# A change to a kernel

A Trainium2 kernel in raw Bass. Each change is traced through the code before it is run; then its result is given, and at the end why.

## The inputs

From the reference program:

~~~python
D_MODEL = 1024
BATCH = 1
SEQ = 1024
DEPTH = 2
GRID_W = 64
CTX_LEN = 256
N_MIXERS = 2
D_RNN = 1024
RG_HEADS = 8
RG_BLOCK = D_RNN // RG_HEADS
RG_CONV = 4
RG_C = 8.0
POOL_WINDOWS = (2, 4, 8, 16)
N_POOL_GROUPS = len(POOL_WINDOWS)
POOL_GROUP = D_MODEL // N_POOL_GROUPS
D_FF = 3 * D_MODEL
FFN_CONV = 3
N_MOD = 6
N_RG_LAYERS = (DEPTH + 1) // 2
N_POOL_LAYERS = DEPTH // 2
EPS = 1e-6
kernel_name = "hybrid_rglru_pool_dit_trunk"
_drawn_inputs = setup_inputs
def setup_inputs(seed: int = 0) -> dict:
    key = jax.random.key(seed)
    ks = iter(jax.random.split(key, 32))
    f32 = jnp.float32
    def nrm(shape, scale):
        return jax.random.normal(next(ks), shape, f32) * scale
    a0 = jax.random.uniform(next(ks), (N_RG_LAYERS, 2, D_RNN), f32, 0.9, 0.999)
    return {
        "x": nrm((BATCH, SEQ, D_MODEL), 1.0),
        "c": nrm((BATCH, D_MODEL), 1.0),
        "ctx": nrm((BATCH, CTX_LEN, D_MODEL), 1.0),
        "c_ctx": nrm((D_MODEL,), 1.0),
        "ada_w": nrm((DEPTH, D_MODEL, N_MOD * D_MODEL), 0.5 * D_MODEL ** -0.5),
        "ada_b": nrm((DEPTH, N_MOD * D_MODEL), 0.01),
        "norm_pre_mix": 1.0 + nrm((DEPTH, D_MODEL), 0.05),
        "norm_post_mix": 1.0 + nrm((DEPTH, D_MODEL), 0.05),
        "norm_pre_ffn": 1.0 + nrm((DEPTH, D_MODEL), 0.05),
        "norm_post_ffn": 1.0 + nrm((DEPTH, D_MODEL), 0.05),
        "rg_w_in": nrm((N_RG_LAYERS, D_MODEL, 2 * D_RNN), D_MODEL ** -0.5),
        "rg_conv_w": nrm((N_RG_LAYERS, RG_CONV, D_RNN), RG_CONV ** -0.5),
        "rg_conv_b": nrm((N_RG_LAYERS, D_RNN), 0.01),
        "rg_gate_a_w": nrm((N_RG_LAYERS, 2, RG_HEADS, RG_BLOCK, RG_BLOCK), RG_BLOCK ** -0.5),
        "rg_gate_a_b": nrm((N_RG_LAYERS, 2, D_RNN), 0.01),
        "rg_gate_x_w": nrm((N_RG_LAYERS, 2, RG_HEADS, RG_BLOCK, RG_BLOCK), RG_BLOCK ** -0.5),
        "rg_gate_x_b": nrm((N_RG_LAYERS, 2, D_RNN), 0.01),
        "rg_lambda": jnp.log(a0) - jnp.log1p(-a0),
        "rg_w_out": nrm((N_RG_LAYERS, D_RNN, D_MODEL), D_RNN ** -0.5),
        "pool_w": nrm((N_POOL_LAYERS, N_POOL_GROUPS, POOL_GROUP, POOL_GROUP), POOL_GROUP ** -0.5),
        "pool_b": nrm((N_POOL_LAYERS, D_MODEL), 0.01),
        "pool_scale": 1.0 + nrm((N_POOL_LAYERS, D_MODEL), 0.1),
        "ffn_w_up": nrm((DEPTH, D_MODEL, 2 * D_FF), D_MODEL ** -0.5),
        "ffn_conv_w": nrm((DEPTH, FFN_CONV, D_FF), FFN_CONV ** -0.5),
        "ffn_conv_b": nrm((DEPTH, D_FF), 0.01),
        "ffn_w_down": nrm((DEPTH, D_FF, D_MODEL), D_FF ** -0.5),
    }
def setup_inputs(seed=0):
    import zlib
    import numpy as np
    out = dict(_drawn_inputs(seed))
    spreads = {}
    factors = {'ctx': 4.244,
     'norm_post_mix': 2.679,
     'norm_post_ffn': 2.917,
     'rg_conv_b': 6.093,
     'rg_gate_a_b': 39.289,
     'rg_gate_x_b': 23.543,
     'pool_b': 8.0,
     'ffn_conv_b': 8.0}
    for name, (base, spread) in spreads.items():
        noise = np.random.default_rng([zlib.crc32(name.encode()), seed]).standard_normal(out[name].shape)
        drawn = base * np.exp(spread * noise) if base else spread * noise
        out[name] = __import__('jax').numpy.asarray(drawn.astype(out[name].dtype))
    for name, factor in factors.items():
        out[name] = (out[name] * factor).astype(out[name].dtype)
    return out
~~~

## The kernel

This version passes the check below. Parts that the changes do not touch are left out, as marked.

~~~python
from contextlib import ExitStack
import concourse.bass as bass
from concourse import mybir
P = 128
D = 1024
T = 1024
NC_ = 256
KT = D // P
HF = 512
NH = 8
FJ = 3 * D // P
GW = 64
GR = T // GW
# ... lines 14 to 28 left out
N_FFN = (NH + 4, NH + 4 + FJ + 1)
# ... lines 30 to 35 left out
def build_trunk(nc, xT, ctxT, params, ada, wA, wB, wC, gatew, poolcnt, ident_in, outT):
    with ExitStack() as top:
        def sb(name, shape, dt=F32, scope=top):
            return scope.enter_context(nc.sbuf_tensor(name, shape, dt))
        def sem(name):
            return top.enter_context(nc.semaphore(name))
        Y = sb("Y", [P, KT, T])
# ... lines 43 to 46 left out
        S = [sb(f"S{i}", [P, T]) for i in range(2)]
# ... lines 48 to 74 left out
        H_hi, H_lo = overlay(("H_hi", [P, KT, T], F32R), ("H_lo", [P, KT, T], F32R))
        ada_first, ctx_x, ctx_sq, diag_c = overlay(
            ("ada_first", [P, ADA0, D]), ("ctx_x", [P, KT, NC_]), ("ctx_sq", [P, KT, NC_]), ("diag_c", [P, 2, P]))
        rec, u, RA0, Hc_hi, Hc_lo, RA1, IB0, IB1, TH0, TH1, gw = overlay(
# ... lines 79 to 88 left out
        acc = (acc0, acc1)
# ... lines 90 to 93 left out
        ps = top.enter_context(nc.psum_tensor("ps", [P, 8, 512], F32))
        AB01, AB23, AB45, AB67 = (ps[:, b:b + 2, :] for b in (0, 2, 4, 6))
        par_full, ctx_full, const_full = sem("par_full"), sem("ctx_full"), sem("const_full")
        x_full = [sem(f"x_full{q}") for q in range(4)]
        res_full = [sem(f"res_full{q}") for q in range(4)]
        ada_first_full = [sem(f"ada_first_full{q}") for q in range(4)]
        e_full = [sem(f"ada_full{i}") for i in range(2)]
        raw_full = {s: sem(f"raw_full_{s}") for s in slots}
        w_hi = {s: sem(f"w_hi_{s}") for s in slots}
        w_ready = {s: sem(f"w_ready_{s}") for s in slots}
        unit_done = {s: sem(f"unit_done_{s}") for s in "AB"}
        gw_full, gate_done, gate_evac = sem("gw_full"), sem("gate_done"), sem("gate_evac")
        memset_done, zeros_ready = sem("memset_done"), sem("zeros_ready")
        silu_done, softplus_step, lam_ready = sem("silu_done"), sem("softplus_step"), sem("lam_ready")
        e_mul, red_made = sem("ada_mul"), sem("ada_red_made")
        ada_out, ada_added, coef_ready = sem("ada_out"), sem("ada_added"), sem("coef_ready")
        sq_made, sum_even, sum_odd = sem("sq_made"), sem("sum_even"), sem("sum_odd")
        ssq_done, rms_made, rstd_made = sem("ssq_done"), sem("rms_made"), sem("rstd_made")
        diag_made, rb_done = sem("diag_made"), sem("rb_done")
        csq_made, cssq_done, crms_made = sem("ctx_sq_made"), sem("ctx_ssq_done"), sem("ctx_rms_made")
        crstd_made, cdiag_made, crb_done = sem("ctx_rstd_made"), sem("ctx_diag_made"), sem("ctx_rb_done")
        cscaled, caffine, chi, hc_ready = sem("ctx_scaled"), sem("ctx_affine"), sem("ctx_hi"), sem("ctx_h_ready")
        x_scaled, affine_made, h_hi = sem("x_scaled"), sem("affine_made"), sem("h_hi")
        h_ready = (sem("h_ready_even"), sem("h_ready_odd"))
        y_scaled, y_evac = sem("y_scaled"), sem("y_evac")
        x_new = (sem("x_new_even"), sem("x_new_odd"))
        rec_evac, conv_step, u_made = sem("rec_evac"), sem("conv_step"), sem("u_made")
        g_made, tanh_made, exp_made, sqrt_made = sem("g_made"), sem("tanh_made"), sem("exp_made"), sem("sqrt_made")
        mult_made, iu_made, b_made = sem("mult_made"), sem("iu_made"), sem("b_made")
        scan_ctx, scan_done, ysum_made, gy_made = sem("scan_ctx"), sem("scan_done"), sem("ysum_made"), sem("gy_made")
        u_evac, tap_done, conv_a, conv_done = sem("u_evac"), sem("tap_done"), sem("conv_a"), sem("conv_done")
        gelu_done, f_mul, f_hi, f_ready = sem("gelu_done"), sem("f_mul"), sem("f_hi"), sem("f_ready")
        d_done, d_added = sem("d_done"), sem("d_added")
        pads_ready, tile_affine = sem("pads_ready"), sem("tile_affine")
        col_loaded = {e: sem(f"col_loaded_{e}") for e in "vp"}
        pool_step = {e: sem(f"pool_step_{e}") for e in "vp"}
        diff_made = {e: sem(f"diff_made_{e}") for e in "vp"}
        diff_hi, diff_ready = {e: sem(f"diff_hi_{e}") for e in "vp"}, {e: sem(f"diff_ready_{e}") for e in "vp"}
        cnt_full = {e: sem(f"cnt_full_{e}") for e in "vp"}
        pool_mm, out_done = sem("pool_mm"), sem("out_done")
# ... lines 134 to 137 left out
        def flat(banks):
            return banks.rearrange("p a b -> p (a b)")
        def hs(h):
            return slice(h * HF, h * HF + HF)
        H_BASE = {0: 0, 1: 16, 2: 24, 4: 40}
        FILL = {0: 0, 1: 2, 3: 4}
        AFFINE_BASE = {0: 0, 1: 8, 3: 16}
# ... lines 145 to 152 stand in the diff
            return (2 if q in (3, 7) else 6) + h
        def wait_h(eng, fill, h, k):
            eng.wait_ge(h_ready[k % 2], H_BASE[fill] // 2 + 4 * h + k // 2 + 1)
# ... lines 156 to 162 left out
        def _(sp_):
            def load_raw(s, n):
                if not (isinstance(n, int) and n == 0):
                    sp_.wait_ge(w_ready[s], n)
                sp_.dma_start(raw[s][:], {"A": wA, "B": wB, "C": wC}[s][n]).then_inc(raw_full[s], 16)
# ... lines 168 to 176 left out
            def load_x(q, dst, full):
                sp_.dma_start(dst[:, 2 * q:2 * q + 2], xT[:, 2 * q:2 * q + 2]).then_inc(full[q], 16)
# ... lines 179 to 232 left out
            sp_.wait_ge(ssq_done, 10)
# ... lines 234 to 241 left out
            for h in range(2):
                for m in range(KT):
                    wait_new(sp_, 3, h, m)
                    sp_.dma_start(outT[:, m, hs(h)], X[:, m, hs(h)]).then_inc(out_done, 16)
            sp_.wait_ge(out_done, 16 * 2 * KT)
        @block.tensor
        def _(pe):
            def product(s, w_cols, pieces, first=True, last=True):
                for w, part in ((W_hi[s], 0), (W_hi[s], 1), (W_lo[s], 0)):
                    for out, hi, lo in pieces:
                        mm = pe.matmul(out, w[:, w_cols:w_cols + P], (hi, lo)[part],
                                       start=first and w is W_hi[s] and part == 0,
                                       stop=last and w is W_lo[s])
                return mm
            def piece(banks, hi, lo, k, h):
                return banks[:, h], hi[:, k, hs(h)], lo[:, k, hs(h)]
            def unit(s, n, banks):
                pe.wait_ge(w_ready[s], n + 1)
# ... lines 260 to 277 stand in the diff
                    mm = pe.matmul(out[:, i:i + 1], red[:, i], ones[:, 0:1], start=True, stop=True)
                mm.then_inc(ada_out, 1)
            def square_sums(q, h):
                n = 2 * q + h
                pe.wait_ge(sum_even, 3 * n + 3)
                pe.wait_ge(sum_odd, 3 * n + 3)
                for t in range(4):
                    for a in range(2):
                        c = h * HF + t * P
                        mm = pe.matmul(ps[:, ssq_bank(q, h), t:t + 1], acc[a][:, c:c + P], ones[:, 0:1],
                                       start=a == 0, stop=a == 1)
                mm.then_inc(ssq_done, 1)
            def spread(q, h):
# ... lines 291 to 301 stand in the diff
                for k in range(KT):
                    mm = pe.matmul(ps[:, 2, 2 * n:2 * n + 2], ada_first[:, n, k * P:k * P + P], silu_c[:, k],
                                   start=k == 0, stop=k == KT - 1)
# ... lines 305 to 311 stand in the diff
                for k in range(KT):
                    mm = pe.matmul(ps[:, 0, t:t + 1], ctx_sq[:, k, t * P:(t + 1) * P], ones[:, 0:1],
                                   start=k == 0, stop=k == KT - 1)
            mm.then_inc(cssq_done, 1)
            pe.wait_ge(cdiag_made, 1)
# ... lines 317 to 341 stand in the diff
                        pieces = [piece(ps[:, 1:3, :], H_hi, H_lo, k, h) for h in range(2)]
                        pieces.append((ps[:, 0, 0:NC_], Hc_hi[:, k], Hc_lo[:, k]))
                        mm = product(s, k * P, pieces, k == 0, k == KT - 1)
# ... lines 345 to 351 stand in the diff
            head(NH - 1, last=True)
            pe.wait_ge(gate_evac, 4 * NH)
            for ks in (range(KT - 1), range(KT - 1, KT)):
                for s, banks in (("A", AB01), ("B", AB23)):
                    pe.wait_ge(w_ready[s], NH + 1)
                    for k in ks:
                        wait_h(pe, 1, 0, k)
                        mm = product(s, k * P, [piece(banks, H_hi, H_lo, k, h) for h in range(2)],
                                     k == 0, k == KT - 1)
                    if KT - 1 in ks:
                        mm.then_inc(unit_done[s], 1)
            ada_columns(4 * NH, 4, ps[:, 4, 0:4])
            with pe.Fori(1, 4) as i:
                pe.wait_ge(y_evac, 2 * i - 1)
                unit("A", NH + i, AB01)
# ... lines 367 to 373 stand in the diff
                pe.wait_ge(f_ready, c + 1)
                for m in range(KT):
# ... lines 376 to 380 left out
                    elif m == 2:
# ... lines 382 to 385 left out
                    product("C", m * P, [(ps[:, b + h], F_hi[:, hs(h)], F_lo[:, hs(h)]) for h in range(2)])\
                        .then_inc(d_done, 1)
            def down_last(L):
                c = FJ * (L + 1) - 1
                pe.wait_ge(w_ready["C"], c + 1)
# ... lines 391 to 394 left out
                for h in range(2):
                    for m in range(KT):
# ... lines 397 to 399 left out
                        product("C", m * P, [(ps[:, 4 + n % 4], F_hi[:, hs(h)], F_lo[:, hs(h)])])\
                            .then_inc(d_done, 1)
            def ffn_step(L, j):
                n, c = N_FFN[L] + j, FJ * L + j
                if not (isinstance(j, int) and j == 0):
# ... lines 405 to 407 left out
                    unit("A", n, AB01)
                    down(L, j - 1)
                    pe.wait_ge(f_mul, c)
                    unit("B", n, AB23)
                if L == 0:
                    if not (isinstance(j, int) and j == 0):
# ... lines 414 to 428 stand in the diff
                pe.wait_ge(w_ready[s], N_POOL + 1)
                if p >= 2:
                    pe.wait_ge(y_evac, 8 + p - 1)
                banks = (AB01, AB23)[p % 2]
                pe.wait_ge(diff_ready[e], 2 * (g % 2) + 2)
                for k in range(2):
# ... lines 435 to 441 stand in the diff
            A = act.activation
            def round_hi(s, n):
                act.wait_ge(raw_full[s], 16 * n + 16)
                if not (isinstance(n, int) and n == 0):
                    act.wait_ge(unit_done[s], n)
                A(W_hi[s][:], raw[s][:], ACT.Copy).then_inc(w_hi[s], 1)
# ... lines 448 to 453 left out
            def square(q, h, p, src):
                n = 2 * q + h
                if p < 2:
                    dst = acc[p]
                    if q:
                        act.wait_ge(ssq_done, n - 1)
                else:
                    dst = S[p % 2]
# ... lines 462 to 467 stand in the diff
                  bias=eps[:, 0:1]).then_inc(rms_made, 1)
            def fill_h(i, L, ffn_part, h):
                for k in range(KT):
                    act.wait_ge(x_scaled, 16 * i + 8 * h + k + 1)
                    c = 48 * L + 24 * ffn_part + k
                    if k % 2 == 0:
                        A(H_hi[:, k, hs(h)], Y[:, k, hs(h)], ACT.Identity, bias=M[:, c:c + 1]).then_inc(h_hi, 1)
                    else:
                        A(Y[:, k, hs(h)], Y[:, k, hs(h)], ACT.Identity, bias=M[:, c:c + 1]).then_inc(affine_made, 1)
                        act.wait_ge(affine_made, AFFINE_BASE[i] + 4 * h + k // 2 + 1)
                        A(H_hi[:, k, hs(h)], Y[:, k, hs(h)], ACT.Copy).then_inc(h_hi, 1)
# ... lines 479 to 490 left out
            A(ctx_sq[:], ctx_x[:], ACT.Square).then_inc(csq_made, 1)
# ... lines 492 to 497 left out
            A(rms_c[:], ps[:, 0, 0:2], ACT.Sqrt, scale=1.0 / D, bias=eps[:, 0:1]).then_inc(crms_made, 1)
# ... lines 499 to 504 left out
            A(Hc_hi[:], ctx_x[:], ACT.Copy).then_inc(chi, 1)
            for h in range(2):
                fill_h(0, 0, 0, h)
            def head(hd):
                first = isinstance(hd, int) and hd == 0
                act.wait_ge(unit_done["A"], hd + 1)
                if not first:
                    act.wait_ge(u_made, hd)
# ... lines 513 to 523 stand in the diff
                        act.wait_ge(scan_done, 2 * hd - 1 + d)
# ... lines 525 to 530 stand in the diff
                        act.wait_ge(gy_made, hd)
                    A(TH[d][:], RA[d][:], ACT.Tanh, scale=s_tanh[:, bass.ds(d * NH + hd, 1)])\
                        .then_inc(tanh_made, 1)
                for d in range(2):
                    A(RA[d][:], RA[d][:], ACT.Exp, scale=s_exp[:, bass.ds(d * NH + hd, 1)]).then_inc(exp_made, 1)
# ... lines 536 to 541 stand in the diff
            with act.Fori(1, NH) as hd:
                head(hd)
            for k in range(KT):
                act.wait_ge(gy_made, k + 1)
                A(H_hi[:, k], Y[:, k], ACT.Copy).then_inc(h_hi, 1)
            for m in range(KT):
                s, n = "AB"[m % 2], NH + m // 2
                act.wait_ge(unit_done[s], n + 1)
# ... lines 550 to 568 stand in the diff
                norm_root(q + 1, 0)
                squares_x(q + 1, i, 1, range(4))
                if fill is not None:
                    fill(0)
                squares_x(q + 1, i, 1, range(4, KT))
                norm_root(q + 1, 1)
                if fill is not None:
                    fill(1)
            def fill_ffn(L, h):
                act.wait_ge(coef_ready, 2 + L)
                fill_h(1 + 2 * L, L, 1, h)
            def ffn_step(L, j):
                n, c = N_FFN[L] + j, FJ * L + j
                static = isinstance(j, int)
                last = static and n + 1 == N_AB
                act.wait_ge(unit_done["A"], n + 1)
                if not (static and c == 0):
                    act.wait_ge(conv_done, c)
                A(Ub[:, 1:T + 1], flat(AB01), ACT.Copy).then_inc(u_evac, 1)
# ... lines 588 to 592 left out
                if not last:
                    round_hi("A", n + 1)
                act.wait_ge(conv_done, c + 1)
                A(S[0][:], S[0][:], ACT.Gelu_apprx_tanh).then_inc(gelu_done, 1)
# ... lines 597 to 599 left out
                A(F_hi[:], S[1][:], ACT.Copy).then_inc(f_hi, 1)
                if not last:
                    round_hi("B", n + 1)
            def ffn(L):
# ... lines 604 to 606 left out
                ffn_step(L, FJ - 1)
                for h in range(2):
# ... lines 609 to 617 stand in the diff
                if t == 0:
                    A(dst, Y[:, k].rearrange("p (r c) -> p r c", c=GW), ACT.Identity, bias=M[:, 48 + k:49 + k])\
                        .then_inc(col_loaded[e], 1)
                else:
                    act.wait_ge(tile_affine, k + 1)
                    act.wait_ge(pool_step[e], pool_steps(e, t - 1) + 1)
                    A(dst, Y[:, k].rearrange("p (r c) -> p r c", c=GW), ACT.Copy).then_inc(col_loaded[e], 1)
# ... lines 625 to 629 left out
            for k in range(KT):
                act.wait_ge(x_scaled, 32 + 8 + k + 1)
                A(Y[:, k], Y[:, k], ACT.Identity, bias=M[:, 48 + k:49 + k]).then_inc(tile_affine, 1)
            for e in "pv":
                load_col(e, 1)
            for t in range(4):
                for e in "pv":
                    act.wait_ge(diff_made[e], t + 1)
                    k = POOL_TILES[e][t]
                    A(H_hi[:, k], Y[:, k], ACT.Copy).then_inc(diff_hi[e], 1)
                    if t + 2 < 4:
                        load_col(e, t + 2)
            for p, mt in enumerate(POOL_OUT):
                if mt in (3, 7):
                    act.wait_ge(unit_done["AB"[mt // 4]], N_POOL + 1)
                else:
                    act.wait_ge(pool_mm, sum(m not in (3, 7) for m in POOL_OUT[:p + 1]))
# ... lines 647 to 657 stand in the diff
        def pool_tile(eng, e, t):
            k = POOL_TILES[e][t]
            w = WINDOWS[k // 2]
            pad, off, colg, row, pts, cnt = {
                "p": (2, 0, col_p, row_p, (pt_p, pt_p), S[0]), "v": (8, 1, col_v, row_v, (pt0, pt1), S[1])}[e]
            n = pool_steps(e, t)
            inner = row[:, pad:pad + GR, :]
            TT = eng.tensor_tensor
# ... lines 666 to 668 left out
            src = colg
            for stage in range(window_stages(w)):
                s = 2 << stage
                lo, hi = pad - (w - s) // 2, pad + GW + (w - s) // 2
                left, right = (1, 0) if s == 2 else (s // 4, -(s // 4))
                if s == w:
                    nxt, dst = None, inner
                else:
                    nxt = pts[stage % 2][:, 0:GR * (GW + 2 * pad)].rearrange("p (r c) -> p r c", c=GW + 2 * pad)
                    dst = nxt[:, :, lo:hi]
# ... lines 679 to 683 left out
                src = nxt
            src, at = row[:].rearrange("p r c -> p (r c)"), 0
            for stage in range(window_stages(w)):
                s = 2 << stage
                lo, hi = pad - (w - s) // 2, pad + GR + (w - s) // 2
# ... lines 689 to 694 left out
                TT(nxt[:, (lo - nxt_at) * GW:(hi - nxt_at) * GW],
                   src[:, (lo - left - at) * GW:(hi - left - at) * GW],
                   src[:, (lo - right - at) * GW:(hi - right - at) * GW], ALU.add).then_inc(pool_step[e], 1)
                n += 1
                src, at = nxt, nxt_at
# ... lines 700 to 702 left out
            TT(own, own, cnt[:], ALU.mult).then_inc(pool_step[e], 1)
            eng.wait_ge(pool_step[e], n + 1)
            eng.wait_ge(tile_affine, k + 1)
            TT(Y[:, k], own, Y[:, k], ALU.subtract).then_inc(diff_made[e], 1)
        def lo_of_diff(eng, e, t):
            k = POOL_TILES[e][t]
            eng.wait_ge(diff_hi[e], t + 1)
            eng.tensor_tensor(H_lo[:, k], Y[:, k], H_hi[:, k].bitcast(F32), ALU.subtract)\
               .then_inc(diff_ready[e], 1)
        @block.gpsimd
        def _(pool):
            TT = pool.tensor_tensor
            def lo_of_unit(s, n):
                pool.wait_ge(w_hi[s], n + 1)
                TT(W_lo[s][:], raw[s][:], W_hi[s][:].bitcast(F32), ALU.subtract).then_inc(w_ready[s], 1)
            def lo_of_odd(i, h):
                for k in range(1, KT, 2):
                    pool.wait_ge(h_hi, H_BASE[FILL[i]] + 8 * h + k + 1)
                    TT(H_lo[:, k, hs(h)], Y[:, k, hs(h)], H_hi[:, k, hs(h)].bitcast(F32), ALU.subtract)\
                        .then_inc(h_ready[1], 1)
            def odd_sum(q, h, p):
                n = 2 * q + h
                pool.wait_ge(sq_made, 8 * n + p + 1)
                if p > 3:
# ... lines 727 to 734 stand in the diff
                    TT(E[i][:], E[i][:], silu_c[:, :, 0:1].to_broadcast([P, KT, P]), ALU.mult)\
                        .then_inc(e_mul, 1)
            def add_odd(i, h, ms):
                for m in ms:
                    if i == 0 and h == 0:
# ... lines 740 to 752 stand in the diff
                    lo(0)
                add_odd(i, 1, (5, 7))
                odd_sums(q + 1, 1)
                if lo:
                    lo(1)
            def fill_ffn(L, h):
                if h == 0:
                    pool.memset(Ub[:, 0:1], 0.0)
                    pool.memset(Ub[:, T + 1:T + 2], 0.0)
                lo_of_odd(1 + 2 * L, h)
# ... lines 763 to 765 left out
            odd_sums(0, 0)
# ... lines 767 to 770 left out
            TT(Hc_lo[:], ctx_x[:], Hc_hi[:].bitcast(F32), ALU.subtract).then_inc(hc_ready, 1)
# ... lines 772 to 779 left out
            def head(hd):
                ada_products(2 * hd)
                lo_of_unit("A", hd + 1)
                lo_of_unit("B", hd + 1)
                pool.wait_ge(u_made, hd + 1)
                for d in range(2):
                    pool.wait_ge(gate_evac, 4 * hd + 2 * d + 2)
                    TT(IB[d][:], IB[d][:], u[:], ALU.mult).then_inc(iu_made, 1)
# ... lines 788 to 791 left out
            for k in range(KT):
                pool.wait_ge(h_hi, H_BASE[1] + k + 1)
# ... lines 794 to 801 stand in the diff
                static = isinstance(j, int)
                last = static and n + 1 == N_AB
# ... lines 804 to 810 left out
                TT(F_lo[:], S[1][:], F_hi[:].bitcast(F32), ALU.subtract).then_inc(f_ready, 1)
                if not last:
                    lo_of_unit("B", n + 1)
            def ffn(L):
                ffn_step(L, 0)
# ... lines 816 to 825 stand in the diff
            pool.memset(row_v[:], 0.0).then_inc(pads_ready, 1)
            for t in range(4):
                pool_tile(pool, "p", t)
# ... lines 829 to 840 stand in the diff
        def _(dve):
            TT, STT, TS = dve.tensor_tensor, dve.scalar_tensor_tensor, dve.tensor_scalar
            def even_sum(q, h, p):
                n = 2 * q + h
                dve.wait_ge(sq_made, 8 * n + p + 1)
                if p > 2:
                    dve.wait_ge(sum_even, 3 * n + p // 2 - 1)
                TT(acc[0][:, hs(h)], acc[0][:, hs(h)], S[0][:, hs(h)], ALU.add).then_inc(sum_even, 1)
# ... lines 849 to 854 stand in the diff
                dve.reciprocal(rstd[:, c], rms[:, c]).then_inc(rstd_made, 1)
                dve.wait_ge(rstd_made, n + 1)
                if q:
                    dve.wait_ge(rb_done, n - 1)
                TT(diag[:, c], ident[:].unsqueeze(1).to_broadcast([P, 4, P]),
                   rstd[:, c].unsqueeze(2).to_broadcast([P, 4, P]), ALU.mult).then_inc(diag_made, 1)
            def ada_sums(p, at, n_used):
                dve.wait_ge(ada_out, n_used)
                for i in range(2):
                    dve.wait_ge(e_mul, 2 * p + i + 1)
                    dve.tensor_reduce(red[:, at + i], E[i][:].rearrange("p k m -> p m k"),
                                      mybir.AxisListType.X, ALU.add).then_inc(red_made, 1)
            def add_ada_bias(out, first, n, count):
                dve.wait_ge(ada_out, count)
                TT(M[:, bass.ds(first, n)], out, col("ada_b", first, n), ALU.add).then_inc(ada_added, 1)
# ... lines 870 to 876 left out
            def scale_tiles(i, q, h, src, fill=True):
                dve.wait_ge(rb_done, 2 * q + h + 1)
                for k in range(KT + (4 if fill else 0)):
# ... lines 880 to 882 left out
                    if fill and k >= 4 and k % 2 == 0:
# ... lines 884 to 886 left out
                        STT(H_lo[:, e, hs(h)], Y[:, e, hs(h)], M[:, c:c + 1], H_hi[:, e, hs(h)].bitcast(F32),
                            ALU.add, ALU.subtract).then_inc(h_ready[0], 1)
            def gate_tiles(i, q, h, ms):
                dve.wait_ge(rb_done, 2 * q + h + 1)
                for m in ms:
                    STT(Y[:, m, hs(h)], Y[:, m, hs(h)], cG[:, i, m:m + 1], ps[:, rb_bank(q, h)],
                        ALU.mult, ALU.mult).then_inc(y_scaled, 1)
                    if m % 2:
                        if i == 0 and h == 0:
                            dve.wait_ge(res_full[m // 2], 16)
# ... lines 897 to 907 stand in the diff
                norm_diagonal(q + 1, 0)
                scale_tiles(i + 1, q + 1, 0, X, fill)
                gate_tiles(i, q, 1, range(4, KT))
                even_sums(q + 1, 1)
                norm_diagonal(q + 1, 1)
                scale_tiles(i + 1, q + 1, 1, X, fill)
            dve.wait_ge(softplus_step, 2)
            TS(sp[:, 2], sp[:, 1], 1.0, None, ALU.add).then_inc(softplus_step, 1)
            dve.wait_ge(softplus_step, 4)
            TS(sp[:, 4], sp[:, 2], -1.0, None, ALU.add).then_inc(softplus_step, 1)
# ... lines 918 to 920 left out
            TT(sp[:, 3], sp[:, 3], sp[:, 5], ALU.add).then_inc(softplus_step, 1)
            TT(sp[:, 4], sp[:, 4], sp[:, 5], ALU.add).then_inc(softplus_step, 1)
            dve.wait_ge(softplus_step, 8)
            dve.reciprocal(sp[:, 6], sp[:, 4]).then_inc(softplus_step, 1)
            TT(sp[:, 3], sp[:, 3], sp[:, 1], ALU.mult).then_inc(softplus_step, 1)
            dve.wait_ge(softplus_step, 10)
            TT(sp[:, 3], sp[:, 3], sp[:, 6], ALU.mult).then_inc(softplus_step, 1)
            TS(sp[:, 7], col("lam", 0, 16), -1.0, 0.0, ALU.mult, ALU.max).then_inc(softplus_step, 1)
            dve.wait_ge(softplus_step, 12)
            TT(sp[:, 3], sp[:, 3], sp[:, 7], ALU.add).then_inc(softplus_step, 1)
# ... lines 931 to 951 left out
            TT(Mc[:], first[:, :, 1], col("ada_b", 0, ADA0), ALU.add).then_inc(ada_added, 1)
            dve.wait_ge(ada_added, 1)
            coefs(0, 0, 0)
            STT(cAc[:], Mc[:, 8:16], 1.0, col("npre_mix", 0, 8), ALU.add, ALU.mult).then_inc(coef_ready, 1)
# ... lines 956 to 958 left out
            def convolve(hd):
                dve.wait_ge(rec_evac, hd + 1)
# ... lines 961 to 969 left out
            def scans(hd, d):
                n = 2 * hd + d + 1
                dve.wait_ge(sqrt_made, n)
                STT(TH[d][:], RA[d][:], 1.0, TH[d][:], ALU.add, ALU.mult).then_inc(mult_made, 1)
                dve.wait_ge(mult_made, n)
                dve.wait_ge(iu_made, n)
                TT(IB[d][:], IB[d][:], TH[d][:], ALU.mult).then_inc(b_made, 1)
# ... lines 977 to 979 left out
                dve.tensor_tensor_scan(h[0], a[0], b[0], 0.0, ALU.mult, ALU.add).then_inc(scan_ctx, 1)
# ... lines 981 to 983 left out
            def combine(hd):
                dve.wait_ge(scan_done, 2 * hd + 2)
                TT(TH[0][:, LAT:TA], TH[0][:, LAT:TA], TH[1][:, LAT:TA], ALU.add).then_inc(ysum_made, 1)
                dve.wait_ge(ysum_made, hd + 1)
                dve.wait_ge(g_made, hd + 1)
                TT(Y[:, hd], Y[:, hd], TH[0][:, LAT:TA], ALU.mult).then_inc(gy_made, 1)
            def head(hd, last=False):
# ... lines 991 to 993 left out
                if not last:
                    convolve(hd + 1)
                    add_ada_bias(ps[:, 3, 0:4], ADA0 + 4 * hd, 4, hd + 2)
# ... lines 997 to 1004 left out
            add_ada_bias(ps[:, 4, 0:4], ADA0 + 4 * (NH - 1), 4, NH + 1)
            dve.wait_ge(ada_added, NH + 1)
# ... lines 1007 to 1015 stand in the diff
                    b = (4, 6, 0)[m % 3]
                    if isinstance(j, int) and j == 0:
                        dve.tensor_copy(Y[:, m], flat(ps[:, b:b + 2, :])).then_inc(d_added, 1)
                    else:
                        TT(Y[:, m], Y[:, m], flat(ps[:, b:b + 2, :]), ALU.add).then_inc(d_added, 1)
            def add_down_last(L):
                q = 3 + 4 * L
                for n in range(2 * KT):
                    h, m = divmod(n, KT)
                    dve.wait_ge(d_done, 8 * (FJ * (L + 1) - 1) + 8 * L + n + 1)
# ... lines 1026 to 1034 stand in the diff
                if not at0:
                    add_down(L, j - 1)
                dve.wait_ge(tap_done, c + 1)
                STT(S[0][:], Ub[:, 0:T], col("ffn_conv_w", 72 * L + j), S[0][:], ALU.mult, ALU.add)\
                    .then_inc(conv_a, 1)
                dve.wait_ge(conv_a, c + 1)
                STT(S[0][:], Ub[:, 2:T + 2], col("ffn_conv_w", 72 * L + 48 + j), S[0][:], ALU.mult, ALU.add)\
# ... lines 1042 to 1045 left out
                dve.wait_ge(unit_done["B"], n + 1)
                if not (isinstance(c, int) and c == 0):
                    dve.wait_ge(f_ready, c)
                TT(S[1][:], S[0][:], flat(AB23), ALU.mult).then_inc(f_mul, 1)
                if L == 0:
                    add_ada_bias(ps[:, 4, 0:2], 48 + 2 * j, 2, NH + 2 + j)
# ... lines 1052 to 1059 left out
            coefs(2, 1, 0)
            coefs(3, 1, 1)
# ... lines 1062 to 1075 stand in the diff
                gate_tiles(3, 7, h, range(KT))
def kernel(**inputs):
# ... lines 1078 to 1083 left out
    def columns(v):
        return v.reshape(-1, P).T
# ... lines 1086 to 1116 left out
~~~

## The check

Each version is built for the chip and then run in the instruction-level simulator with its race detector on. The run must end, and the outputs must be finite and agree with the reference within bounds. A version can fail by a data race, a semaphore race, a deadlock, NaN or inf, wrong values, a read of memory that it has not written, or a refusal by the build. The simulator fills memory that was never written with NaN and refuses most reads of bytes that still belong to an earlier tile. The race detector takes semaphore waits and drains, with what follows from them, as order. Queue order serves between TensorE's matmuls and transposes, except in the row-tile case below; on another engine it does not order a compute instruction's write after an earlier compute instruction's read, whatever the distance. It also counts as data races, when nothing orders them, two engines on one PSUM bank and 32-partition quadrant, reads included; two matmuls from different row tiles of one tiling mode into one bank and quadrant; and two Pool instructions in which different Q7 cores both read or both write the same 16 partitions, the cores being counted from each operand's start partition. A wait on an engine's compute instruction covers its earlier compute instructions. Most reads of SBUF or PSUM bytes last written under another tensor's name are refused, padding included.

## Change 1, to the kernel above

~~~diff
--- before.py
+++ after.py
@@ -145,8 +145,10 @@
         POOL_TILES = {"p": (0, 1, 2, 3), "v": (4, 5, 6, 7)}
         POOL_GROUPS = (0, 2, 3, 1)
         POOL_OUT = tuple(2 * g + m for g in POOL_GROUPS for m in range(2))
-        def tiles_of(q):
-            return POOL_OUT if q == 5 else tuple(range(KT))
+        def last_odd_sum(dve, n, cols, count):
+            dve.wait_ge(sq_made, 8 * n + 8 * count)
+            dve.wait_ge(sum_odd, 3 * n + 2 * count)
+            dve.tensor_tensor(acc[1][:, cols], acc[1][:, cols], S[1][:, cols], ALU.add).then_inc(sum_odd, count)
         def ssq_bank(q, h):
             return (0 if q in (3, 7) else 4) + h
         def rb_bank(q, h):
@@ -260,18 +262,17 @@
                 for k in range(KT):
                     mm = product(s, k * P, [piece(banks, H_hi, H_lo, k, h) for h in range(2)], k == 0, k == KT - 1)
                 mm.then_inc(unit_done[s], 1)
-            def first_units(fill, units, context=None):
-                for h in range(2):
-                    for s, n, banks in units:
-                        pe.wait_ge(w_ready[s], n + 1)
-                        for k in range(KT):
-                            wait_h(pe, fill, h, k)
-                            pieces = [piece(banks, H_hi, H_lo, k, h)]
-                            if context is not None and h == 0 and s == "A":
-                                pieces.append((context, Hc_hi[:, k], Hc_lo[:, k]))
-                            mm = product(s, k * P, pieces, k == 0, k == KT - 1)
-                        if h == 1:
-                            mm.then_inc(unit_done[s], 1)
+            def first_units(fill, units, h, context=None):
+                for s, n, banks in units:
+                    pe.wait_ge(w_ready[s], n + 1)
+                    for k in range(KT):
+                        wait_h(pe, fill, h, k)
+                        pieces = [piece(banks, H_hi, H_lo, k, h)]
+                        if context is not None and h == 0 and s == "A":
+                            pieces.append((context, Hc_hi[:, k], Hc_lo[:, k]))
+                        mm = product(s, k * P, pieces, k == 0, k == KT - 1)
+                    if h == 1:
+                        mm.then_inc(unit_done[s], 1)
             def ada_columns(n_red, n, out):
                 pe.wait_ge(red_made, n_red)
                 for i in range(n):
@@ -291,11 +292,9 @@
                 pe.wait_ge(diag_made, 2 * q + h + 1)
                 pe.matmul(ps[:, rb_bank(q, h)], ones[:], diag[:, 4 * h:4 * h + 4], start=True, stop=True)\
                     .then_inc(rb_done, 1)
-            def norms(*qs):
-                for q in qs:
-                    for h in range(2):
-                        square_sums(q, h)
-                        spread(q, h)
+            def norm(q, h):
+                square_sums(q, h)
+                spread(q, h)
             pe.wait_ge(silu_done, 1)
             for n in range(ADA0):
                 pe.wait_ge(ada_first_full[n // 4], 16)
@@ -305,7 +304,8 @@
                 if n == 7:
                     pe.wait_ge(const_full, 16)
                     pe.wait_ge(memset_done, 3)
-                    norms(0)
+                    norm(0, 0)
+                    norm(0, 1)
             mm.then_inc(ada_out, 1)
             pe.wait_ge(csq_made, 1)
             for t in range(2):
@@ -317,25 +317,26 @@
             pe.matmul(ps[:, 3, 0:NC_], ones[:], diag_c[:], start=True, stop=True).then_inc(crb_done, 1)
             def head(hd, last=False):
                 if not (isinstance(hd, int) and hd == 0):
-                    pe.wait_ge(gate_evac, 4 * hd - 1)
+                    pe.wait_ge(gate_evac, 4 * hd)
                     ada_columns(4 * hd, 4, ps[:, 3, 0:4])
+                    pe.wait_ge(g_made, hd)
                     unit("B", hd, AB67)
                 pe.wait_ge(gw_full, 16 * hd + 16)
                 pe.wait_ge(u_made, hd + 1)
                 for gi in range(4):
                     if gi == 0:
+                        pe.wait_ge(rec_evac, hd + 1)
+                    elif gi == 1:
                         pe.wait_ge(ada_added, hd + 1)
-                    elif gi == 1:
-                        pe.wait_ge(rec_evac, hd + 1)
                     else:
                         pe.wait_ge(gate_evac, 4 * hd + gi - 1)
-                    b = 3 if gi % 2 == 0 else 0
+                    b = 3 * (gi % 2)
                     for out, src in ((ps[:, b, 0:NC_], u[:, 0:NC_]), (ps[:, b + 1], u[:, LAT:LAT + HF]),
                                      (ps[:, b + 2], u[:, LAT + HF:TA])):
                         mm = pe.matmul(out, gw[:, gi], src, start=True, stop=True)
                     mm.then_inc(gate_done, 1)
                 if not last:
-                    pe.wait_ge(gate_evac, 4 * hd + 4)
+                    pe.wait_ge(gate_evac, 4 * hd + 3)
                     s, n = "A", hd + 1
                     pe.wait_ge(w_ready[s], n + 1)
                     for k in range(KT):
@@ -345,7 +346,8 @@
                     mm.then_inc(unit_done[s], 1)
             pe.wait_ge(hc_ready, 1)
             pe.wait_ge(ada_added, 1)
-            first_units(0, (("A", 0, ps[:, 1:3, :]), ("B", 0, AB67)), context=ps[:, 0, 0:NC_])
+            for h in range(2):
+                first_units(0, (("A", 0, ps[:, 1:3, :]), ("B", 0, AB67)), h, context=ps[:, 0, 0:NC_])
             head(0)
             with pe.Fori(1, NH - 1) as hd:
                 head(hd)
@@ -367,7 +369,8 @@
                 pe.wait_ge(y_evac, 2 * i)
                 unit("B", NH + i, AB23)
             pe.wait_ge(ada_added, NH + 1)
-            norms(1, 2)
+            norm(1, 0)
+            norm(1, 1)
             def down(L, j):
                 c = FJ * L + j
                 pe.wait_ge(w_ready["C"], c + 1)
@@ -414,15 +417,19 @@
                         pe.wait_ge(d_added, 8 * j - 1)
                     ada_columns(4 * NH + 2 * j + 2, 2, ps[:, 4, 0:2])
             def ffn(L):
-                first_units(2 + 2 * L, (("A", N_FFN[L], AB01), ("B", N_FFN[L], AB23)))
+                for h in range(2):
+                    norm(2 + 4 * L, h)
+                    first_units(2 + 2 * L, (("A", N_FFN[L], AB01), ("B", N_FFN[L], AB23)), h)
                 ffn_step(L, 0)
                 ffn_step(L, 1)
                 with pe.Fori(2, FJ) as j:
                     ffn_step(L, j)
                 down_last(L)
-                norms(3 + 4 * L)
+                norm(3 + 4 * L, 0)
+                norm(3 + 4 * L, 1)
             ffn(0)
-            norms(4)
+            norm(4, 0)
+            norm(4, 1)
             for p, mt in enumerate(POOL_OUT):
                 g, m = divmod(mt, 2)
                 s, e = ("A", "p") if g < 2 else ("B", "v")
@@ -435,7 +442,8 @@
                     mm = product(s, (g % 2) * 512 + k * 256 + m * P,
                                  [piece(banks, H_hi, H_lo, 2 * g + k, h) for h in range(2)], k == 0, k == 1)
                 mm.then_inc(unit_done[s] if mt in (3, 7) else pool_mm, 1)
-            norms(5, 6)
+            norm(5, 0)
+            norm(5, 1)
             ffn(1)
         @block.scalar
         def _(act):
@@ -462,6 +470,15 @@
                     if p >= 4:
                         act.wait_ge((sum_even, sum_odd)[p % 2], 3 * n + p // 2 - 1)
                 A(dst[:, hs(h)], src[:, hs(h)], ACT.Square).then_inc(sq_made, 1)
+            def square_whole(q, p, src):
+                if p < 2:
+                    dst = acc[p]
+                    act.wait_ge(ssq_done, 2 * q)
+                else:
+                    dst = S[p % 2]
+                    if p >= 4:
+                        act.wait_ge((sum_even, sum_odd)[p % 2], 6 * q + 2 * (p // 2 - 1))
+                A(dst[:], src, ACT.Square).then_inc(sq_made, 2)
             def norm_root(q, h):
                 act.wait_ge(ssq_done, 2 * q + h + 1)
                 A(rms[:, 4 * h:4 * h + 4], ps[:, ssq_bank(q, h), 0:4], ACT.Sqrt, scale=1.0 / D,
@@ -513,11 +530,8 @@
                 A(rec[:, 2:2 + NC_], ps[:, 0, 0:NC_], ACT.Copy)
                 A(rec[:, 2 + LAT:2 + TA], flat(ps[:, 1:3, :]), ACT.Copy).then_inc(rec_evac, 1)
                 round_hi("A", hd + 1)
-                act.wait_ge(unit_done["B"], hd + 1)
-                A(Y[:, hd], flat(AB67), ACT.Gelu_apprx_tanh).then_inc(g_made, 1)
-                round_hi("B", hd + 1)
                 for gi in range(4):
-                    d, b = gi // 2, 3 if gi % 2 == 0 else 0
+                    d, b = gi // 2, 3 * (gi % 2)
                     dst, name = ((RA[d], "gate_a_b"), (IB[d], "gate_x_b"))[gi % 2]
                     act.wait_ge(gate_done, 4 * hd + gi + 1)
                     if not first:
@@ -525,6 +539,7 @@
                     A(dst[:, 0:NC_], ps[:, b, 0:NC_], ACT.Sigmoid, bias=col(name, d * NH + hd))
                     A(dst[:, LAT:TA], flat(ps[:, b + 1:b + 3, :]), ACT.Sigmoid, bias=col(name, d * NH + hd))\
                         .then_inc(gate_evac, 1)
+                round_hi("B", hd + 1)
                 for d in range(2):
                     act.wait_ge(gate_evac, 4 * hd + 2 * d + 2)
                     if not first:
@@ -536,6 +551,8 @@
                 for d in range(2):
                     act.wait_ge(tanh_made, 2 * hd + d + 1)
                     A(TH[d][:], TH[d][:], ACT.Sqrt).then_inc(sqrt_made, 1)
+                act.wait_ge(unit_done["B"], hd + 1)
+                A(Y[:, hd], flat(AB67), ACT.Gelu_apprx_tanh).then_inc(g_made, 1)
             act.wait_ge(lam_ready, 1)
             act.wait_ge(zeros_ready, 1)
             head(0)
@@ -550,19 +567,14 @@
                 A(Y[:, m], flat((AB01, AB23)[m % 2]), ACT.Copy).then_inc(y_evac, 1)
                 round_hi(s, n + 1)
                 act.wait_ge(y_evac, m + 1)
-                square(1, 0, m, Y[:, m])
+                square_whole(1, m, Y[:, m])
             round_down(0, 0)
-            def squares_y(q, h):
-                for p, m in enumerate(tiles_of(q)):
-                    square(q, h, p, Y[:, m])
             def squares_x(q, i, h, ms):
                 for m in ms:
                     wait_new(act, i, h, m)
                     square(q, h, m, X[:, m])
-            def next_stream(q, i, out_squares, fill):
+            def next_stream(q, i, fill):
                 norm_root(q, 0)
-                if out_squares:
-                    squares_y(q, 1)
                 squares_x(q + 1, i, 0, range(4))
                 norm_root(q, 1)
                 squares_x(q + 1, i, 0, range(4, KT))
@@ -609,9 +621,9 @@
                     for m in range(KT):
                         act.wait_ge(d_added, 8 * (FJ * (L + 1) - 1) + 8 * L + 8 * h + m + 1)
                         square(3 + 4 * L, h, m, Y[:, m])
-            next_stream(1, 0, True, lambda h: fill_ffn(0, h))
+            next_stream(1, 0, lambda h: fill_ffn(0, h))
             ffn(0)
-            next_stream(3, 1, False, None)
+            next_stream(3, 1, None)
             def load_col(e, t):
                 k, pad = POOL_TILES[e][t], {"p": 2, "v": 8}[e]
                 dst = {"p": col_p, "v": col_v}[e][:, :, pad:pad + GW]
@@ -647,11 +659,11 @@
                 A(Y[:, mt], flat((AB01, AB23)[p % 2]), ACT.Identity, scale=col("pool_scale", mt),
                   bias=pbs[:, mt:mt + 1]).then_inc(y_evac, 1)
                 act.wait_ge(y_evac, 8 + p + 1)
-                square(5, 0, p, Y[:, mt])
+                square_whole(5, p, Y[:, mt])
                 if mt == 7:
                     round_hi("B", N_FFN[1])
             round_hi("A", N_FFN[1])
-            next_stream(5, 2, True, lambda h: fill_ffn(1, h))
+            next_stream(5, 2, lambda h: fill_ffn(1, h))
             ffn(1)
             norm_root(7, 0)
             norm_root(7, 1)
@@ -727,8 +739,13 @@
                     pool.wait_ge(sum_odd, 3 * n + p // 2 - 1)
                 TT(acc[1][:, hs(h)], acc[1][:, hs(h)], S[1][:, hs(h)], ALU.add).then_inc(sum_odd, 1)
             def odd_sums(q, h):
-                for p in range(3, KT, 2):
+                for p in (3, 5):
                     odd_sum(q, h, p)
+            def odd_sum_whole(q, p):
+                pool.wait_ge(sq_made, 16 * q + 2 * (p + 1))
+                if p > 3:
+                    pool.wait_ge(sum_odd, 6 * q + 2 * (p // 2 - 1))
+                TT(acc[1][:], acc[1][:], S[1][:], ALU.add).then_inc(sum_odd, 2)
             def ada_products(p):
                 for i in range(2):
                     pool.wait_ge(e_full[i], 16 * p + 16)
@@ -740,13 +757,8 @@
                         pool.wait_ge(res_full[m // 2], 16)
                     pool.wait_ge(y_scaled, 16 * i + 8 * h + m + 1)
                     TT(X[:, m, hs(h)], X[:, m, hs(h)], Y[:, m, hs(h)], ALU.add).then_inc(x_new[1], 1)
-            def next_stream(q, i, sums_ready, lo, pads=None):
-                if sums_ready:
-                    odd_sums(q, 1)
-                add_odd(i, 0, (1, 3))
-                if not sums_ready:
-                    odd_sums(q, 1)
-                add_odd(i, 0, (5, 7))
+            def next_stream(q, i, lo):
+                add_odd(i, 0, (1, 3, 5, 7))
                 add_odd(i, 1, (1, 3))
                 odd_sums(q + 1, 0)
                 if lo:
@@ -794,8 +806,8 @@
                 TT(H_lo[:, k], Y[:, k], H_hi[:, k].bitcast(F32), ALU.subtract).then_inc(h_ready[k % 2], 1)
             for m in range(KT):
                 lo_of_unit("AB"[m % 2], NH + m // 2 + 1)
-                if m in (3, 5, 7):
-                    odd_sum(1, 0, m)
+                if m in (3, 5):
+                    odd_sum_whole(1, m)
             lo_of_unit("C", 0)
             def ffn_step(L, j):
                 n, c = N_FFN[L] + j, FJ * L + j
@@ -816,10 +828,11 @@
                 with pool.Fori(1, FJ - 1) as j:
                     ffn_step(L, j)
                 ffn_step(L, FJ - 1)
-                odd_sums(3 + 4 * L, 0)
-            next_stream(1, 0, False, lambda h: fill_ffn(0, h))
+                for h in range(2):
+                    odd_sums(3 + 4 * L, h)
+            next_stream(1, 0, lambda h: fill_ffn(0, h))
             ffn(0)
-            next_stream(3, 1, True, None)
+            next_stream(3, 1, None)
             pool.wait_ge(rb_done, 10)
             for grid in (col_p, row_p, col_v):
                 pool.memset(grid[:], 0.0)
@@ -829,12 +842,12 @@
                 if t:
                     lo_of_diff(pool, "p", t - 1)
             lo_of_diff(pool, "p", 3)
-            odd_sums(5, 0)
+            for p in (3, 5):
+                odd_sum_whole(5, p)
             lo_of_unit("B", N_FFN[1])
             lo_of_unit("A", N_FFN[1])
-            next_stream(5, 2, False, lambda h: fill_ffn(1, h))
+            next_stream(5, 2, lambda h: fill_ffn(1, h))
             ffn(1)
-            odd_sums(7, 1)
             add_odd(3, 0, (1, 3, 5, 7))
             add_odd(3, 1, (1, 3, 5, 7))
         @block.vector
@@ -849,6 +862,14 @@
             def even_sums(q, h):
                 for p in range(2, KT, 2):
                     even_sum(q, h, p)
+                last_odd_sum(dve, 2 * q + h, hs(h), 1)
+            def even_sums_whole(q):
+                for p in range(2, KT, 2):
+                    dve.wait_ge(sq_made, 16 * q + 2 * (p + 1))
+                    if p > 2:
+                        dve.wait_ge(sum_even, 6 * q + 2 * (p // 2 - 1))
+                    TT(acc[0][:], acc[0][:], S[0][:], ALU.add).then_inc(sum_even, 2)
+                last_odd_sum(dve, 2 * q, slice(0, T), 2)
             def norm_diagonal(q, h):
                 n, c = 2 * q + h, slice(4 * h, 4 * h + 4)
                 dve.wait_ge(rms_made, n + 1)
@@ -897,11 +918,9 @@
                         dve.wait_ge(y_scaled, 16 * i + 8 * h + m)
                         TT(X[:, m - 1, hs(h)], X[:, m - 1, hs(h)], Y[:, m - 1, hs(h)], ALU.add)\
                             .then_inc(x_new[0], 1)
-            def next_stream(q, i, sums_ready, fill):
+            def next_stream(q, i, fill):
                 norm_diagonal(q, 0)
                 gate_tiles(i, q, 0, range(KT))
-                if not sums_ready:
-                    even_sums(q, 1)
                 norm_diagonal(q, 1)
                 gate_tiles(i, q, 1, range(4))
                 even_sums(q + 1, 0)
@@ -1007,9 +1026,9 @@
             coefs(1, 0, 1)
             gates(0, 0, 0)
             gates(1, 0, 1).then_inc(coef_ready, 1)
-            even_sums(1, 0)
+            even_sums_whole(1)
             dve.wait_ge(coef_ready, 2)
-            next_stream(1, 0, False, True)
+            next_stream(1, 0, True)
             def add_down(L, j):
                 for m in range(KT):
                     dve.wait_ge(d_done, 8 * (FJ * L + j) + 8 * L + m + 1)
@@ -1026,9 +1045,12 @@
                     TT(Y[:, m, hs(h)], Y[:, m, hs(h)], ps[:, 4 + n % 4], ALU.add).then_inc(d_added, 1)
                     if n in (4, 6, 8):
                         even_sum(q, 0, n - 2)
+                    if n == 9:
+                        last_odd_sum(dve, 2 * q, hs(0), 1)
                     if n in (12, 14):
                         even_sum(q, 1, n - 10)
                 even_sum(q, 1, 6)
+                last_odd_sum(dve, 2 * q + 1, hs(1), 1)
             def ffn_step(L, j):
                 n, c = N_FFN[L] + j, FJ * L + j
                 at0 = isinstance(j, int) and j == 0
@@ -1062,14 +1084,14 @@
             gates(2, 1, 0)
             gates(3, 1, 1).then_inc(coef_ready, 1)
             dve.wait_ge(coef_ready, 3)
-            next_stream(3, 1, True, False)
+            next_stream(3, 1, False)
             for t in range(4):
                 pool_tile(dve, "v", t)
                 if t:
                     lo_of_diff(dve, "v", t - 1)
             lo_of_diff(dve, "v", 3)
-            even_sums(5, 0)
-            next_stream(5, 2, False, True)
+            even_sums_whole(5)
+            next_stream(5, 2, True)
             ffn(1)
             for h in range(2):
                 norm_diagonal(7, h)
~~~

### Trace

1. Hunks in order.
   - `tiles_of` goes. `last_odd_sum` arrives (acc[1], S[1], `sum_odd`, on DVE).
   - PE: `first_units` takes `h`, and `norms` becomes `norm(q, h)`.
   - PE `head`: gate banks become `3 * (gi % 2)`; waits move to `gate_evac` 4hd, `g_made` hd, `rec_evac`/`ada_added` swapped, and 4hd+3.
   - PE `ffn`: `norm(2+4L, h)` is interleaved with the first units.
   - ACT: `square_whole` (full width, `sq_made` +2). The Gelu and `round_hi("B")` move later in `head`. `squares_y` goes.
   - Pool: odd sums cover only p = 3 and 5, plus `odd_sum_whole` (+2); `next_stream` is reordered.
   - DVE: `even_sums` ends with `last_odd_sum`; `even_sums_whole` (+2); `add_down_last` gains `last_odd_sum` at n == 9 and at the end.

2. Gate banks. gi 0 and 2 write banks 0-2; gi 1 and 3 write banks 3-5.
   - gi 0 follows `rec_evac` hd+1, which covers the reads of banks 0-2.
   - gi 1 follows `ada_added` hd+1, which covers the read of `ps[:, 3, 0:4]`.
   - gi 2 waits 4hd+1 and gi 3 waits 4hd+2, the evacuation of the same banks.
   - The next A unit writes banks 0-2 after 4hd+3, which is gi 2's evacuation. `ada_columns` in bank 3 waits 4hd, the previous head's gi 3.
   - At hd=3 these values are 13, 14, 15 and 12. All four hazards close.

3. Does the late Gelu leave AB67 exposed, or form a cycle?
   - PE writes AB67 for head hd after `pe.wait_ge(g_made, hd)`, which closes the bank.
   - ACT head hd waits `gy_made` hd. That needs `combine(hd-1)`, which needs `g_made` hd, issued at the end of ACT head hd-1.
   - If `combine` stood after `add_ada_bias`, the latter needs `ada_out` hd+1. PE issues that before its `g_made` wait, so no cycle arises there.
   - `round_hi("B", hd + 1)` now follows the gates. The SP order of the `gw` and B loads is left out, so a cycle through SP cannot be judged.

4. Interleaved first units. At L=0, h=0, `wait_h(pe, 2, 0, k)` needs `fill(0)`.
   - ACT issues it after `norm_root(2, 0)` and `squares_x(2, 0, 1, range(4))`.
   - Those need `add_odd(0, 1, (1, 3))`, which Pool issues before `lo(0)`.
   - DVE's `scale_tiles` for h=0 precedes its work on `norm_diagonal(2, 1)`. Nothing there needs `norm(2, 1)`, so no deadlock.

5. `sum_odd` now has two incrementers, Pool and DVE. Can Pool's first add for n+1 stand in for DVE's third increment of n?
   - In `next_stream`, `norm_root(q+1, 0)` precedes `squares_x(q + 1, i, 1, range(4))` on ACT. PE's wait has therefore passed before that half's squares.
   - From (q,1) to (q+1,0), Pool runs `odd_sums(q + 1, 0)` after `add_odd(i, 1, (1, 3))`. Its `y_scaled` wait follows `rb_done` 2q+2, hence PE's wait for 3n+3.
   - For q=3, the square (3,1,3) waits for the `d_added` of n=11. DVE issues that after the `last_odd_sum` at n=9, and a wait on an engine's compute instruction covers its earlier compute instructions.
   - For q=0 the ACT lines are left out, so the order between the halves cannot be checked.

6. Increments of 2 on compute instructions: the Trainium skill's overview, "Trainium Kernel Development and Optimization", gives compute semaphores as incrementing by 1. It reports no refusal for a larger step, so this stays a small open risk of a build failure.

7. `square_whole` for q=1. Tiles 0 and 1 go to `acc[p]` after `ssq_done` 2, when both norms of q=0 have read acc. p=2 and p=3 write the full S[0] and S[1]; their last readers for q=0 are covered by the same wait.
   - p=4 waits `sum_even` 6+2 = 8 and p=6 waits 10. p=5 and p=7 wait `sum_odd` 8 and 10.
   - Pool supplies 8 at m=3 and 10 at m=5. DVE supplies `sum_even` 8, 10 and 12. The producer side is consistent.
   - For q=5, S[0] and S[1] held the counts. ACT has waited `diff_made[e]` up to 4 for both e, so the overwrite closes.

8. Who consumes these counts? `square_sums` is unchanged: `pe.wait_ge(sum_even, 3 * n + 3)` and `pe.wait_ge(sum_odd, 3 * n + 3)`, with n = 2q+h.
   - For q=1, h=0, n=2 and both thresholds are 9.
   - After q=0 both counters stand at 6 by the formulas. `sum_even` then goes 8 (p=2), 10 (p=4), 12 (p=6). `sum_odd` goes 8 (p=3), 10 (p=5), 12 (`last_odd_sum`, p=7).
   - Threshold 9 is passed at 10, before the last add in each chain. In the old per-half scheme h=0 made exactly three increments of 1, so 9 meant complete. Now completeness is 12, and only `norm(1, 1)` waits for that.

9. Does another wait hold PE back before `norm(1, 0)`?
   - The loop `pe.Fori(1, 4)` last waits `y_evac` 6 and issues `unit("B", 11, AB23)`. Then comes `ada_added` NH+1 = 9, then `norm(1, 0)`. None of these waits involves the sum for p=6 or p=7.
   - The tile 7 square needs `y_evac` 8, which comes after that unit. Its sum follows `dve.wait_ge(sq_made, 8 * n + 8 * count)` = 32.
   - PE's matmuls read `acc[a][:, c:c + P]` for columns 0-511 of both accumulators.
   - DVE's `last_odd_sum` writes `acc[1][:, 0:T]` after waits on `sq_made` 32 and `sum_odd` 10 only. It waits on nothing from PE, so no edge runs either way.
   - The p=6 add on acc[0] waits `sq_made` 30 and `sum_even` 10, again nothing from PE. `diag_made` 3 is waited for only in `spread(1, 0)`, after the reads.

10. q=5 repeats this: n=10 gives threshold 33, the base is 30, and the whole sums reach 32, 34 and 36. PE passes at 34. q = 2, 3, 4, 6 and 7 add by halves, three increments of 1 each, so their thresholds mean completion.

11. Ranking. The first certain fault is at q=1. PE reads acc[0] and acc[1] in `norm(1, 0)` with no order against DVE's last full-width adds, so two engines touch the same SBUF bytes unordered on every schedule. The same reads would also miss squares of tiles 6 and 7 and bend the norm, but the race is met first. A semaphore race at q=0 and a load-order cycle rest on omitted lines, and the step of 2 on compute semaphores is only a small doubt. The forecast is a data race.

Verdict before the run: it fails with a data race (chance of passing: 4 in 100).

### Result

The version failed with a semaphore race.

~~~text
SemaphoreRace: PE (I-409) waits for semaphore $143 sum_odd >= 3, which can be met by Pool (I-3625) (incremented it to 2), DVE (I-4110) (incremented it to 3) and also by Pool (I-3625) (incremented it to 2), DVE (I-4110) (incremented it to 3), Pool (I-3627) (incremented it to 4), Pool (I-3630) (incremented it to 5): on hardware the wait may pass after either.
~~~

## Trying a fix

PE's `sum_odd` wait for 3 (q=0, h=0) counts Pool's adds for p=3 and p=5 and DVE's third. Pool's next add, p=3 of h=1, waits only for `sq_made` 12. At q=0 `square` has no `ssq_done` wait, so nothing orders that add after DVE's third or after PE's wait: the increments to 4 and 5 may come first. Moving p=7 to DVE in `last_odd_sum` set this off; step 5 left q=0 open. A repair must order Pool's first add of each half after the preceding half's third. Waiting for 3n in `odd_sum` does so for all half-width sums. Whole sums already follow `ssq_done` 2 or 10. The same slip, a count met too early, stands in `square_sums`: at q=1 and 5, h=0, thresholds 9 and 33 precede 12 and 36, as steps 8 to 10 found.

~~~diff
--- before.py
+++ after.py
@@ -281,6 +281,7 @@
             def square_sums(q, h):
                 n = 2 * q + h
-                pe.wait_ge(sum_even, 3 * n + 3)
-                pe.wait_ge(sum_odd, 3 * n + 3)
+                complete = 6 * q + 6 if q in (1, 5) else 3 * n + 3
+                pe.wait_ge(sum_even, complete)
+                pe.wait_ge(sum_odd, complete)
                 for t in range(4):
                     for a in range(2):
@@ -736,5 +737,5 @@
                 n = 2 * q + h
                 pool.wait_ge(sq_made, 8 * n + p + 1)
-                if p > 3:
+                if n or p > 3:
                     pool.wait_ge(sum_odd, 3 * n + p // 2 - 1)
                 TT(acc[1][:, hs(h)], acc[1][:, hs(h)], S[1][:, hs(h)], ALU.add).then_inc(sum_odd, 1)
~~~

Pool's wait for 3 puts the increments to 4 and 5 after all three that PE counts; later halves follow likewise, with 12 and 36 after the whole sums. PE now waits for 12 and 36 before reading either accumulator at q=1 and 5, and those last sums wait on nothing from PE's norms. The new risk is a cycle through left-out q=0 lines. Full-width squares may also meet an overlaid tensor whose declaration is left out. A pass is likelier than not. Chance of passing: 77 in 100.

The patched version passed the check.

The run confirms that 3 now means complete at q = 0 and that the new waits close no cycle; the patched version was not run on a chip. The patch cures the fault: Pool's first add of a half waits for DVE's last of the half before. At q = 0 it gives up the overlap of those two adds. The try's "must" is too strict: letting DVE's last add raise a semaphore of its own, on which PE waits, would serve as well. Of the two increments that the try says may come first, only one can precede DVE's third, that of the p = 3 add of h = 1. The p = 5 add waits for `sum_odd` 4, which cannot be reached without DVE's. The first hunk, with thresholds 12 and 36, was not tested alone. The forecast's cycle and overlay risks were guesses at left-out lines.

## Why change 1 failed

A wait for at least a count is safe against an increment it did not count, but which could fill the count in place of one it did, only when that increment is ordered after the wait, or after the increments it counted. Before the change Pool made all three adds of a half, so its own order gave the second and 3 meant complete. At q = 0 nothing gave either once DVE made the third.

For the whole sums the rule is plainer: a threshold means completion only if it exceeds every value short of the last add. With steps of 2 it must lie above 10 and above 34; the patch takes the final counts, 12 and 36.

The wait can pass too early on a chip too, because a count does not tell who raised it; the Trainium skill's page "DMA: Bandwidth & Descriptors" describes the same mix-up for two DMAs on one semaphore.

The trace in hindsight. Step 5 asked the right question, then left the one failing pair open: "For q=0 the ACT lines are left out". The printed parts already pointed there: `square` waits for `ssq_done` only under `if q:`, `odd_sum` at p = 3 waits only for `sq_made`, and the halves are disjoint. Only a left-out line could have supplied the order, and the message shows that none does.

Step 11 ranked the q = 1 race as first met, although q = 0 comes earlier on PE and the check knows semaphore races as a class of their own.

The arithmetic of steps 8 to 10 holds for the failing version: 9 is passed at 10, and 33 at 34. That data race is likely real, but no run showed it; the patched version waits for 12 and 36 instead. The doubt in step 6 is answered by the pass, which keeps the increments of 2. Step 5's orders for q = 3 and within `next_stream` hold.

To carry over. When a change moves one increment of a counted semaphore to another engine, check at every wait whether the old engine's next increments can fill the count first, starting with the first round, where guards such as `if q:` drop the waits.
